# A change to a kernel

A Trainium2 kernel in raw Bass. Each change is traced through the code before it is run; then its result is given, and at the end why.

## The inputs

From the reference program:

~~~python
D_MODEL = 1024
BATCH = 1
SEQ = 1024
DEPTH = 1
DEC_BATCH = 8
DEC_SEQ = 8
PAST_LEN = 2048
PAGE_SIZE = 128
HEAD_DIM = 64
MLA_HEADS = 8
MLA_Q_RANK = 256
MLA_KV_RANK = 128
MLA_NOPE = 64
MLA_ROPE = 32
MLA_V = 64
DIL_HEADS = 8
DIL_PAIRS = ((128, 1), (512, 4), (2048, 16))
MAX_WINDOW = 2048
D_MIX = MLA_HEADS * MLA_V + DIL_HEADS * HEAD_DIM
IN_COLS = MLA_Q_RANK + MLA_KV_RANK + MLA_ROPE + 3 * DIL_HEADS * HEAD_DIM
D_FF = 2816
CONV_W = 3
ROPE_THETA = 10000.0
EPS = 1e-6
Q_BLOCK = 128
NEG = -1e30
MLA_SCALE = (MLA_NOPE + MLA_ROPE) ** -0.5
DIL_SCALE = HEAD_DIM ** -0.5
kernel_name = "hymba_mla_dilated_swa_convffn_step"
_drawn_inputs = setup_inputs
def setup_inputs(seed: int = 0) -> dict:
    key = jax.random.key(seed)
    ks = jax.random.split(key, 32)
    f32 = jnp.float32
    def nrm(k, shape, scale):
        return jax.random.normal(k, shape, f32) * scale
    def gain(k, shape):
        return 1.0 + 0.05 * jax.random.normal(k, shape, f32)
    n_pages = PAST_LEN // PAGE_SIZE
    n_pool = (DEC_BATCH * n_pages * 5) // 4
    w_buf = min(MAX_WINDOW, PAST_LEN)
    page_table = jax.random.permutation(ks[0], n_pool)[:DEC_BATCH * n_pages].reshape(DEC_BATCH, n_pages).astype(jnp.int32)
    return {
        "x_prompt": nrm(ks[1], (BATCH, SEQ, D_MODEL), 1.0),
        "x_sample": nrm(ks[2], (DEC_BATCH, DEC_SEQ, D_MODEL), 1.0),
        "cache_kv_latent": nrm(ks[3], (DEPTH, n_pool, PAGE_SIZE, MLA_KV_RANK), 1.0),
        "cache_k_rope": nrm(ks[4], (DEPTH, n_pool, PAGE_SIZE, MLA_ROPE), 1.0),
        "state_win_k": nrm(ks[5], (DEPTH, DEC_BATCH, w_buf, DIL_HEADS, HEAD_DIM), 1.0),
        "state_win_v": nrm(ks[6], (DEPTH, DEC_BATCH, w_buf, DIL_HEADS, HEAD_DIM), 1.0),
        "state_ffn_conv": nrm(ks[7], (DEPTH, DEC_BATCH, CONV_W - 1, D_FF), 1.0),
        "page_table": page_table,
        "g_attn": gain(ks[8], (DEPTH, D_MODEL)),
        "w_in": nrm(ks[9], (DEPTH, D_MODEL, IN_COLS), D_MODEL ** -0.5),
        "g_q_a": gain(ks[10], (DEPTH, MLA_Q_RANK)),
        "w_q_b": nrm(ks[11], (DEPTH, MLA_Q_RANK, MLA_HEADS * (MLA_NOPE + MLA_ROPE)), MLA_Q_RANK ** -0.5),
        "g_kv_a": gain(ks[12], (DEPTH, MLA_KV_RANK)),
        "w_uk": nrm(ks[13], (DEPTH, MLA_KV_RANK, MLA_HEADS * MLA_NOPE), MLA_KV_RANK ** -0.5),
        "w_uv": nrm(ks[14], (DEPTH, MLA_KV_RANK, MLA_HEADS * MLA_V), MLA_KV_RANK ** -0.5),
        "w_out": nrm(ks[15], (DEPTH, D_MIX, D_MODEL), D_MIX ** -0.5),
        "g_ffn": gain(ks[16], (DEPTH, D_MODEL)),
        "w_gate": nrm(ks[17], (DEPTH, D_MODEL, D_FF), D_MODEL ** -0.5),
        "w_up": nrm(ks[18], (DEPTH, D_MODEL, D_FF), D_MODEL ** -0.5),
        "conv_w": nrm(ks[19], (DEPTH, CONV_W, D_FF), CONV_W ** -0.5),
        "conv_b": nrm(ks[20], (DEPTH, D_FF), 0.01),
        "w_down": nrm(ks[21], (DEPTH, D_FF, D_MODEL), D_FF ** -0.5),
        "g_final": gain(ks[22], (D_MODEL,)),
    }
def setup_inputs(seed=0):
    import zlib
    import numpy as np
    out = dict(_drawn_inputs(seed))
    spreads = {}
    factors = {'cache_k_rope': 3.695, 'g_q_a': 8.0, 'conv_b': 8.0}
    for name, (base, spread) in spreads.items():
        noise = np.random.default_rng([zlib.crc32(name.encode()), seed]).standard_normal(out[name].shape)
        drawn = base * np.exp(spread * noise) if base else spread * noise
        out[name] = __import__('jax').numpy.asarray(drawn.astype(out[name].dtype))
    for name, factor in factors.items():
        out[name] = (out[name] * factor).astype(out[name].dtype)
    return out
~~~

## The kernel

This version passes the check below. Parts that the changes do not touch are left out, as marked.

~~~python
import concourse.bass as bass
from concourse import mybir
from contextlib import ExitStack
import numpy as np
F32 = mybir.dt.float32
F32R = mybir.dt.float32r
I32 = mybir.dt.int32
ALU = mybir.AluOpType
ACT = mybir.ActivationFunctionType
AX = mybir.AxisListType
P = 128
D_MODEL = 1024
SEQ = 1024
DEC_B = 8
DEC_T = 8
PAST = 2048
# ... lines 17 to 28 left out
HUGE = 3e38
# ... lines 30 to 34 left out
NT = PT + 1
NS = DEC_B * DEC_T
TOK = SEQ + NS
KC = D_MODEL // P
# ... lines 39 to 93 left out
class Step:
    last = False
    def __init__(self, n, half, odd):
        self.n, self.half, self.odd = n, half, odd
        self.first = isinstance(n, int) and n == 0
        self.second = isinstance(n, int) and n == 1
# ... lines 100 to 102 left out
    def of(n):
        step = Step(n, n // 2, n % 2)
        if n:
            step.back = Step.of(n - 1)
        return step
def staged(eng, prep, main, count=NT, lead=None):
    turns = (count - 2) // 2
    if lead is None:
        prep(Step.of(0))
        prep(Step.of(1))
    else:
        lead()
    main(Step.of(0))
    with eng.Fori(0, turns) as it:
        for u in range(2):
            here = Step(it * 2 + (1 + u), it + u, (1 + u) % 2)
            ahead = Step(it * 2 + (2 + u), it + 1, u)
            ahead.back = here
            prep(ahead)
            main(here)
    for n in range(2 * turns + 1, count):
        here, ahead = Step.of(n), Step.of(n + 1)
        here.last = n == count - 1
        if not here.last:
            ahead.last = n + 1 == count - 1
            prep(ahead)
        main(here)
def project(nc, sem, io):
    ctx = ExitStack()
    with ctx:
# ... lines 133 to 162 left out
        xms, xrs, cms, crs, half, eps = (st[:, a:b] for a, b in ((0, 1), (1, 2), (2, 4), (4, 6), (6, 8), (8, 10)))
# ... lines 164 to 166 left out
        S = {n: sem(n) for n in (
            "p_const wload0 wload1 wload2 wload3 xload0 xload1 rload0 rload1 w_hi w_lo p_half x_ms x_eps x_rs xn_ok xT_ps xT_hi xT_lo "
            "z0_ps z1_ps z2_ps z3_ps c_ms c_eps c_rs cn_ok cT_ps cT_hi cT_lo kr_a kr_ok d_a dq_ok dk_ok dv_ok "
            "q_ps q_nope q_a q_ok kv_ps k_nope k_rope v_ok "
            "o_c o_kr o_dq o_dk o_dv o_q o_k o_v sink").split()}
# ... lines 172 to 195 left out
        def _(sp):
            def load_x(t, src, rows=P):
                sp.dma_start(x[t.odd][0:rows, :], src).then_inc(S[f"xload{t.odd}"], 16)
            def load_rot(t, src, rows=P):
                sp.dma_start(rot[t.odd][0:rows, :], src).then_inc(S[f"rload{t.odd}"], 16)
            def load_w(n):
                if n >= SLOTS:
                    sp.wait_ge(S["w_lo"], n - SLOTS + 1)
# ... lines 204 to 263 left out
        def _(pool):
            nc.gpsimd.memset(half, -0.5).then_inc(S["p_half"], 1)
            nc.gpsimd.memset(eps, EPS).then_inc(S["p_half"], 1)
            pool.wait_ge(S["p_half"], 2)
            def rows_root(t):
                pool.wait_ge(S["x_ms"], t.n + 1)
                nc.gpsimd.tensor_tensor(xms, xms, eps[:, 0:1], ALU.add).then_inc(S["x_eps"], 1)
                pool.wait_ge(S["x_eps"], t.n + 1)
                nc.gpsimd.tensor_tensor(xrs, xms, half[:, 0:1], ALU.pow).then_inc(S["x_rs"], 1)
            def main(t):
                pool.wait_ge(S["c_ms"], t.n + 1)
                nc.gpsimd.tensor_tensor(cms, cms, eps, ALU.add).then_inc(S["c_eps"], 1)
# ... lines 276 to 279 left out
            def lead():
                rows_root(Step.of(0))
                rows_root(Step.of(1))
            staged(pool, lambda t: None, main, lead=lead)
        @block.scalar
        def _(act):
            def weights(a, b):
                for n in range(a, b):
                    act.wait_ge(S[f"wload{n % SLOTS}"], 16 * (n // SLOTS + 1))
                    nc.scalar.copy(flat(loads[n][1], n), slot(n)).then_inc(S["w_hi"], 1)
            def square(t):
                act.wait_ge(S[f"xload{t.odd}"], t.half * 16 + 16)
# ... lines 292 to 296 left out
            def prep(t):
                for i in range(2):
# ... lines 299 to 301 left out
                    nc.scalar.copy(xT_h[t.odd][:, 4 * i:4 * i + 4, :], xp[i][:]).then_inc(S["xT_hi"], 1)
            def main(t):
# ... lines 304 to 340 left out
            def lead():
                square(Step.of(0))
                weights(0, 4)
                prep(Step.of(0))
                weights(4, 8)
                square(Step.of(1))
                prep(Step.of(1))
                weights(8, len(loads))
            staged(act, prep, main, lead=lead)
        @block.vector
        def _(dve):
            def weights(a, b):
                for n in range(a, b):
                    dve.wait_ge(S["w_hi"], n + 1)
                    nc.vector.tensor_tensor(flat(loads[n][2], n), slot(n), flat(loads[n][1], n).bitcast(F32),
                                            ALU.subtract).then_inc(S["w_lo"], 1)
# ... lines 357 to 362 left out
            def prep(t):
# ... lines 364 to 379 left out
            def main(t):
# ... lines 381 to 391 left out
                dve.wait_ge(S[f"rload{t.odd}"], t.half * 16 + 16)
# ... lines 393 to 413 left out
            def lead():
                normalize(Step.of(0))
                weights(0, 4)
                prep(Step.of(0))
                weights(4, 8)
                normalize(Step.of(1))
                prep(Step.of(1))
                weights(8, len(loads))
            staged(dve, prep, main, lead=lead)
        @block.tensor
        def _(pe):
            def prep(t):
                if t.first:
                    pe.wait_ge(S["p_const"], 64)
                pe.wait_ge(S["xn_ok"], t.n + 1)
                for i in range(2):
                    if not t.first:
# ... lines 431 to 443 left out
            def group(t, g):
                c0, n = GROUPS[g]
                if t.first:
                    pe.wait_ge(S["w_lo"], need[g])
# ... lines 448 to 450 left out
                product(zp[g][:, 0:n], [(xT_h[t.odd][:, k, :], xT_l[t.odd][:, k, :], win_h[:, k, c0:c0 + n],
                                         win_l[:, k, c0:c0 + n]) for k in range(KC)], f"z{g}_ps")
            def main(t):
# ... lines 454 to 457 left out
                if not t.first:
# ... lines 459 to 464 left out
                if t.first:
                    pe.wait_ge(S["w_lo"], need["q"])
# ... lines 467 to 471 left out
                if t.first:
                    pe.wait_ge(S["w_lo"], need["kv"])
# ... lines 474 to 476 left out
            staged(pe, prep, main)
class Ring:
    def __init__(self, nc, sem, ps, tag, count):
        self.banks = [ps(f"{tag}_bank{i}", [P, 512]) for i in range(count)]
        self.S = {n: sem(f"{tag}_{n}") for n in ("bank_ps", "bank_hi", "bank_d", "bank_a")}
        self.use, self.by, self.free, self.high = {}, [], {}, {}
    def plan(self, turns, sides):
        used = {eng: [(e, sides[i].bank_use(e)) for i, e in turns[eng] if sides[i].bank_use(e)]
                for eng in ("tensor", "scalar", "vector")}
        self.by = [e for e, _ in used["tensor"]]
        self.use = {e: u for u, e in enumerate(self.by)}
        self.high = {e: n + 1 for n, e in enumerate(e for e, kind in used["scalar"] if kind == "hd")}
        self.free = {e: ("bank_a", n + 1) for n, e in enumerate(e for e, kind in used["scalar"] if kind == "a")}
        self.free |= {e: ("bank_d", n + 1) for n, e in enumerate(e for e, kind in used["vector"] if kind != "a")}
# ... lines 491 to 506 left out
class PromptSide:
    def __init__(self, nc, sem, sb, ps, io, kind, ring):
        self.nc, self.io, self.kind, self.ring = nc, io, kind, ring
# ... lines 510 to 530 left out
        self.S = {n: sem(t(n)) for n in (
            "table q_in0 q_in1 k_in0 k_in1 v_in k_lo k_ok v_hi v_lo neg_go exp recip norm o_ps o_a o_d o_out0 o_out1 sink").split()}
# ... lines 533 to 539 left out
    def plan(self):
        E = self.events = []
        def prep(n, what, f):
            for h in self.heads():
                E.append((("prep", n, what, h, f), 0.45))
# ... lines 545 to 550 left out
        prep(0, 0, 0)
        prep(0, 1, 0)
# ... lines 553 to 558 left out
        for k in range(self.STEPS):
# ... lines 560 to 566 left out
            if s == 0:
                if n:
                    pass
                else:
                    prep(0, 0, 1)
                prep(n, 1, 1)
# ... lines 573 to 576 left out
            if s == 5 and more:
                prep(n + 1, 0, 0)
                E.append((("split_v", n + 1), 0))
            if s == 6 and more:
                prep(n + 1, 1, 0)
# ... lines 582 to 592 left out
            if s == 7 and more:
                prep(n + 1, 0, 1)
# ... lines 595 to 598 left out
        for e, _ in E:
            if e[0] == "prep" and e[2] == 1:
# ... lines 601 to 603 left out
    def bank_use(self, e):
        return {"prep": "hd", "score": "d", "turn": "hd"}.get(e[0])
    def sync(self, sp, e):
        S, io, nc = self.S, self.io, self.nc
        what = e[0]
        if what in ("load_qk", "load_v"):
            n = e[1]
            rows = lambda ap: ap.rearrange("(j p) c -> p j c", p=P)
            c = slice(n * 2 * self.d, (n + 1) * 2 * self.d)
            cv = slice(n * 2 * HD, (n + 1) * 2 * HD)
            q, k, v = self.src
            if what == "load_qk":
                if n:
                    self.ring.ready(sp, ("prep", n - 1, 1, self.heads()[-1], 1))
                for f in range(2):
                    j = slice(4 * f, 4 * f + 4)
# ... lines 620 to 628 left out
        elif what == "store":
# ... lines 630 to 632 left out
            sp.dma_start(io["s_o"][self.row0 + n, :, f * 512:(f + 1) * 512], self.ot[:, f * 512:(f + 1) * 512])\
# ... lines 634 to 638 left out
        S, nc = self.S, self.nc
# ... lines 640 to 657 left out
    def scalar(self, act, e):
        S, R, nc = self.S, self.ring.S, self.nc
        if e[0] == "prep":
            _, n, what, h, f = e
            cols = slice(f * 512, f * 512 + 512)
# ... lines 663 to 666 left out
            if self.kind == 0:
                nc.scalar.copy(hi[0:QK, h, cols], bank[0:QK]).then_inc(R["bank_hi"], 1)
            else:
                for j in range(2):
                    src = bank[j * HD:(j + 1) * HD]
                    if what == 1:
                        nc.scalar.copy(self.kl[HD:P, j, cols], src).then_inc(S["sink"], 1)
                    nc.scalar.copy(hi[0:HD, j, cols], src).then_inc((S["sink"], R["bank_hi"])[j], 1)
        elif e[0] == "swap":
            _, n, f = e
            cols = slice(f * 512, f * 512 + 512)
            self.ring.done(act, ("prep", n, 1, 0, f))
            nc.scalar.copy(self.kl[0:HD, :, cols], self.kh[HD:P, :, cols]).then_inc(S["k_ok"], 1)
# ... lines 680 to 702 left out
    def vector(self, dve, e):
        S, R, nc = self.S, self.ring.S, self.nc
        if e[0] == "prep":
            _, n, what, h, f = e
            cols = slice(f * 512, f * 512 + 512)
            hi, lo, bank = (self.qh, self.kh)[what], (self.ql, self.kl)[what], self.ring.hi(dve, e)
            if self.kind == 0:
                nc.vector.tensor_tensor(lo[0:QK, h, cols], bank[0:QK], hi[0:QK, h, cols].bitcast(F32),
                                        ALU.subtract).then_inc(R["bank_d"], 1)
                return
            for j in range(2):
                nc.vector.tensor_tensor(hi[HD:P, j, cols], bank[j * HD:(j + 1) * HD],
                                        hi[0:HD, j, cols].bitcast(F32), ALU.subtract)\
# ... lines 716 to 755 left out
    def tensor(self, pe, e):
        S, R, nc = self.S, self.ring.S, self.nc
        if e[0] == "prep":
# ... lines 759 to 768 left out
        elif e[0] == "score":
            _, k, h, c = e
            n, s = divmod(k, PT)
            rows = slice(s * P, (s + 1) * P)
            c0, w = self.chunks(s)[c]
            cols = slice(c0, c0 + w)
            out = self.ring.take(pe, e)[:, 0:w]
            if s % 4 == 0 and h == 0 and c == 0:
                for what in range(2):
                    self.ring.done(pe, ("prep", n, what, self.heads()[-1], s // 4))
                if self.kind == 1:
                    pe.wait_ge(S["k_ok"], self.k_units["prep", n, 1, 0, s // 4])
            if self.kind == 0:
                r, terms = slice(0, QK), ((self.qh, self.kh), (self.qh, self.kl), (self.ql, self.kh))
            else:
                r, terms = slice(0, P), ((self.qh, self.kh), (self.qh, self.kl))
            for i, (x, y) in enumerate(terms):
                last = nc.tensor.matmul(out, x[r, h, rows], y[r, h, cols], start=(i == 0), stop=(i == len(terms) - 1))
# ... lines 787 to 797 left out
        elif e[0] == "value":
# ... lines 799 to 806 left out
            for u in range(self.units[s]):
                self.ring.done(pe, ("turn", k, u))
                for kb in range(2 * u, min(2 * u + 2, s + 1)):
                    for i, (x, y) in enumerate(((vh, self.ph), (vh, self.pl), (vl, self.ph))):
# ... lines 811 to 813 left out
class LatentSide:
    def __init__(self, nc, sem, sb, ps, io, prompt):
        self.nc, self.io = nc, io
# ... lines 817 to 847 left out
        self.S = {n: sem("m_" + n) for n in (
            "pages const q_in w_in new_in c_new0 c_new1 c_new2 qn_ok q3_h q3_l w_h w_l rw3_h rw3_l pre_h "
            "r3_h r3_l c_hi cs neg_go turn_go exp recip stored").split()}
# ... lines 851 to 857 left out
    def plan(self):
        B = DEC_B
        E = self.events = []
        early = self.early = [("setup",), ("load", 0, 0), ("load", 0, 1), ("load", 0, 2), ("load", 0, 3), ("pre_uk",), ("pre_qn",), ("pre_qr",), ("pre_new",),
                              ("pre_lat", 0), ("pre_lat", 1), ("rows", 0)]
        early += [("load", 1, i) for i in range(4)]
        for g in range(4 * B + 6):
            b, h = divmod(g, 4)
            if h == 3 and b + 2 < B:
                E.append((("load", b + 2, 0), 0))
            if h < 3 and 1 <= b and b + 1 < B:
                E.append((("load", b + 1, h + 1), 0))
# ... lines 870 to 899 left out
    def half(self, b):
        return slice(b % 2 * NS, b % 2 * NS + NS)
    def sync(self, sp, e):
        S, io = self.S, self.io
        if e[0] == "setup":
# ... lines 905 to 910 left out
            for i in range(2):
                sp.dma_start(self.fresh[i * NS:(i + 1) * NS, :], io["fresh"]).then_inc(S["const"], 16)
                sp.dma_start(self.fold[i * NS:(i + 1) * NS, :], io["ident"][0:NS, 0:NS]).then_inc(S["const"], 16)
            sp.wait_ge(S["pages"], 16)
        elif e[0] == "load":
# ... lines 916 to 936 left out
        elif e[0] == "final":
            self.ring.done(sp, e)
            sp.dma_start(io["s_o"].rearrange("k p t -> p k t")[:, 0:PAIRS, SEQ:TOK], self.oT[:]).then_inc(S["stored"], 16)
# ... lines 940 to 942 left out
        S, nc = self.S, self.nc
# ... lines 944 to 977 left out
        S, R, nc = self.S, self.ring.S, self.nc
# ... lines 979 to 1045 left out
    def vector(self, dve, e):
        S, R, nc = self.S, self.ring.S, self.nc
# ... lines 1048 to 1073 left out
        elif k in ("s", "s_new"):
# ... lines 1075 to 1077 left out
            if k == "s":
                src, tab, cols = bank[rows, :], self.zero[rows, 0:512], slice(512 * h, 512 * h + 512)
            else:
                src, tab, cols = bank[rows, 0:DEC_T], self.fresh[rows, :], slice(PAST, PAST + DEC_T)
            if e == ("s_new", 0):
                dve.wait_ge(S["const"], 64)
# ... lines 1084 to 1087 left out
            low, at = HUGE, 0
            if k == "s":
                self.ring.done(dve, ("s", e[1] - 1) if h else ("s_new", b))
                low, at = self.st[rows, h:h + 1], h + 1
            dve.sem_inc(S["neg_go"])
            nc.vector.tensor_tensor_reduce(out=self.pr[rows, cols], in0=src, in1=tab, scale=-MLA_SCALE, scalar=low,
                                           op0=ALU.add, op1=ALU.min, accum_out=self.st[rows, at:at + 1]).then_inc(R["bank_d"], 1)
# ... lines 1095 to 1108 left out
        elif k == "fold":
            b = e[1]
            t = slice(b * DEC_T, (b + 1) * DEC_T)
# ... lines 1112 to 1114 left out
    def tensor(self, pe, e):
        S, R, nc = self.S, self.ring.S, self.nc
        k = e[0]
        def product(out, terms):
            for i, (a, b) in enumerate(terms):
# ... lines 1120 to 1145 left out
        elif k == "pre_lat":
# ... lines 1147 to 1149 left out
            row = slice(j * HD, (j + 1) * HD)
# ... lines 1151 to 1169 left out
        elif k in ("s", "s_new"):
            b = e[1] // 4 if k == "s" else e[1]
            pair = slice(b - b % 2, b - b % 2 + 2)
# ... lines 1173 to 1180 left out
            else:
# ... lines 1182 to 1186 left out
                t = slice(b * DEC_T, (b + 1) * DEC_T)
                x, xl, y, out = self.cwT_h[:, t], self.cwT_l[:, t], self.rwT[:, t], bank[:, 0:DEC_T]
                product(out, ((qh, x), (qh, xl), (ql, x), (qr, y))).then_inc(R["bank_ps"], 1)
        elif k in ("p", "p_new"):
# ... lines 1191 to 1195 left out
            if k == "p":
                for j in range(8):
                    at = (8 * e[2] + j) * P
                    last = nc.tensor.transpose(bank[:, j * NS:(j + 1) * NS], self.pr[rows, at:at + P], one)
# ... lines 1200 to 1210 left out
        elif k == "fold":
            b = e[1]
            self.ring.done(pe, ("o", b))
            if b == 0:
                pe.wait_ge(S["const"], 64)
            product(bank[:, 0:NS], [(self.oe[:, i * P:(i + 1) * P], self.fold[:]) for i in range(2)])\
                .then_inc(R["bank_ps"], 1)
        elif k == "final":
            self.ring.done(pe, ("fold", DEC_B - 1))
            pe.wait_ge(S["w_l"], 1)
            for h in range(HEADS):
                cols = slice(h // 2 * P, h // 2 * P + P)
                last = product(bank[:, h * NS:(h + 1) * NS], ((self.wuv_h[:, cols], self.ol_h[:, h]),
                                                                (self.wuv_h[:, cols], self.ol_l[:, h]),
                                                                (self.wuv_l[:, cols], self.ol_h[:, h])))
            last.then_inc(R["bank_ps"], 1)
def weave(sides, spans):
    timed = []
    for i, (side, (a, b)) in enumerate(zip(sides, spans)):
        for n, e in enumerate(side.early if i else ()):
# ... lines 1231 to 1236 left out
def turns_of(order, later):
    return {eng: [x for _, x in sorted(((n + later.get(eng, {}).get((x[0], x[1][0]), 0), x) for n, x in enumerate(order)),
                                       key=lambda at: at[0])]
            for eng in ("sync", "gpsimd", "scalar", "vector", "tensor")}
LATENT_LATER = {
    "gpsimd": {(0, "over"): 8, (0, "split_v"): 11},
    "scalar": {(0, "exp"): 1, (0, "out"): 4, (0, "prep"): -1, (0, "turn"): -2, (1, "cT"): 2, (1, "exp"): 5,
        (1, "final"): 8, (1, "p"): -1, (1, "pre_qr"): 8, (1, "pre_uk"): -3, (1, "setup"): 5},
    "vector": {(0, "out"): -1, (0, "prep"): 1, (0, "score"): -1, (1, "cT"): 4, (1, "fold"): 3, (1, "p"): 1,
        (1, "s"): 2, (1, "s_new"): 1, (1, "setup"): 9},
    "tensor": {(0, "prep"): -1, (0, "turn"): -2, (1, "cT"): 2, (1, "final"): 5, (1, "fold"): 1, (1, "o"): -1,
        (1, "p"): 3},
}
DILATED_LATER = {
    "gpsimd": {(1, "v_split"): -15},
    "scalar": {(0, "exp"): 3, (0, "out"): 4, (0, "prep"): -3, (0, "swap"): 5, (1, "exp"): 3, (1, "fold"): 2,
        (1, "k_turn"): -1, (1, "q_block"): -4},
    "vector": {(0, "over"): -3, (0, "score"): -1, (1, "pre"): 3, (1, "score"): 1, (1, "value"): 2},
    "tensor": {(0, "prep"): -5, (0, "turn"): -2, (0, "value"): 2, (1, "k_turn"): -1, (1, "score"): 1},
# ... lines 1256 to 1289 left out
class WindowSide:
    def __init__(self, nc, sem, sb, ps, io, prompt):
        self.nc, self.io = nc, io
# ... lines 1293 to 1311 left out
        self.S = {n: sem("w_" + n) for n in (
            "const q_in k_in0 k_in1 k_in2 k_new0 k_new1 k_new2 v_in0 v_in1 v_new0 v_new1 pads neg_go turn_go "
            "qb s_ps s_free exp recip v_hi v_ok o_ps o_ok stored").split()}
        self.plan()
    KEYS = ((96, 96, 96, 96), (96 + DEC_T, 96, 96, 96), (P, P, P, P))
    AT = (0, 384, 776)
# ... lines 1318 to 1349 left out
    def half(self, b):
        return slice(b % 2 * NS, b % 2 * NS + NS)
# ... lines 1352 to 1361 left out
    def sync(self, sp, e):
        S, io = self.S, self.io
        if e[0] == "setup":
            sp.dma_start(self.q[:], io["s_dq"][SEQ:TOK, :]).then_inc(S["q_in"], 16)
        elif e[0] == "pre":
            for i in range(2):
                sp.dma_start(self.window[i * NS:(i + 1) * NS, :], io["window"]).then_inc(S["const"], 16)
                sp.dma_start(self.own[i * NS:(i + 1) * NS, :], io["own"]).then_inc(S["const"], 16)
            sp.dma_start(self.fold[:], io["fold"]).then_inc(S["const"], 16)
# ... lines 1371 to 1380 left out
        elif e[0] == "final":
            self.ring.done(sp, ("fold", DEC_B - 1))
            sp.dma_start(io["s_o"].rearrange("k p t -> p k t")[:, PAIRS:, SEQ:TOK], self.oT[:]).then_inc(S["stored"], 16)
# ... lines 1384 to 1386 left out
        S, nc = self.S, self.nc
# ... lines 1388 to 1406 left out
    def scalar(self, act, e):
        S, R, nc = self.S, self.ring.S, self.nc
# ... lines 1409 to 1411 left out
        elif e[0] == "q_block":
# ... lines 1413 to 1418 left out
            for qb, qT in ((self.qb_h[b % 2], self.qT_h), (self.qb_l[b % 2], self.qT_l)):
                block = qb[:, b % 2 * NS:].rearrange("p (i n) -> p i n", i=PAIRS)
                for i in range(2):
                    r = slice(i * HD, (i + 1) * HD)
# ... lines 1423 to 1436 left out
        elif e[0] == "p_turn":
# ... lines 1438 to 1440 left out
            t, n, r = ((slice(0, 8), 8, FAR_ROWS + DEC_T), (slice(8, 12), 4, P))[i]
# ... lines 1442 to 1447 left out
    def vector(self, dve, e):
        S, R, nc = self.S, self.ring.S, self.nc
# ... lines 1450 to 1459 left out
        elif e[0] == "score":
# ... lines 1461 to 1466 left out
            cols = slice(self.AT[u], self.AT[u] + w)
            dve.wait_ge(S["s_ps"], g + 1)
            if g == 3:
                dve.wait_ge(S["const"], 80)
# ... lines 1471 to 1477 left out
            nc.vector.tensor_tensor_reduce(
                out=self.pr[rows, cols], in0=self.SC[rows, 0:w], in1=self.window[rows, cols], scale=-DIL_SCALE,
                scalar=low, op0=ALU.add, op1=ALU.min, accum_out=self.st[rows, u:u + 1]).then_inc(S["s_free"], 1)
        elif e[0] == "p_turn":
# ... lines 1482 to 1488 left out
            t, n, r = ((slice(0, 8), 8, FAR_ROWS + DEC_T), (slice(8, 12), 4, P))[i]
# ... lines 1490 to 1501 left out
    def tensor(self, pe, e):
        S, R, nc = self.S, self.ring.S, self.nc
# ... lines 1504 to 1510 left out
        elif e[0] == "k_turn":
# ... lines 1512 to 1518 left out
            at = 0
            for t, n in enumerate(self.KEYS[u]):
                last = nc.tensor.transpose(bank[:, at:at + n], self.k[m % 3][0:n, t, i * P:(i + 1) * P], self.ident[0:n, 0:n])
                at += n
            last.then_inc(R["bank_ps"], 1)
        elif e[0] == "score":
# ... lines 1525 to 1533 left out
            x = slice(i * P, (i + 1) * P)
            qh, ql = self.qb_h[b % 2], self.qb_l[b % 2]
            for n, (a, k) in enumerate(((qh, self.kT_h), (qh, self.kT_l), (ql, self.kT_h))):
# ... lines 1537 to 1539 left out
        elif e[0] == "p_turn":
# ... lines 1541 to 1544 left out
            for t in range((8, 4)[i]):
                u = 2 if i else t // 4
                at = self.AT[u] + sum(self.KEYS[u][:t % 4])
                n = P if i else FAR_ROWS + DEC_T
                last = nc.tensor.transpose(bank[0:n, t * NS:(t + 1) * NS], self.pr[rows, at:at + n], self.ident[rows, rows])
            last.then_inc(R["bank_ps"], 1)
        elif e[0] == "value":
# ... lines 1552 to 1557 left out
            for t, n in enumerate(self.KEYS[u]):
# ... lines 1559 to 1573 left out
        ps = lambda n, s: ctx.enter_context(nc.psum_tensor(n, s, F32))
        ring = Ring(nc, sem, ps, "l", 5)
        prompt = PromptSide(nc, sem, sb, ps, io, 1, ring)
        sample = WindowSide(nc, sem, sb, ps, io, prompt)
        sides = (prompt, sample)
        turns = turns_of(weave(sides, ((0, 1), (0.04, 0.97))), DILATED_LATER)
        ring.plan(turns, sides)
        block = ctx.enter_context(nc.Block())
        @block.sync
        def _(sp):
            for i, e in turns["sync"]:
                sides[i].sync(sp, e)
            for side in sides:
                side.sync_end(sp)
        @block.gpsimd
        def _(pool):
            for i, e in turns["gpsimd"]:
                sides[i].gpsimd(pool, e)
        @block.scalar
        def _(act):
            for i, e in turns["scalar"]:
                sides[i].scalar(act, e)
        @block.vector
        def _(dve):
            for i, e in turns["vector"]:
                sides[i].vector(dve, e)
        @block.tensor
        def _(pe):
            for i, e in turns["tensor"]:
                sides[i].tensor(pe, e)
def output_projection(nc, sem, io):
    acc, hT_h, hT_l = io["acc"], io["hT_h"], io["hT_l"]
    ctx = ExitStack()
    with ctx:
        sb = lambda n, s, d=F32: ctx.enter_context(nc.sbuf_tensor(n, s, d))
        ps = lambda n, s: ctx.enter_context(nc.psum_tensor(n, s, F32))
        wh = sb("o_wh", [P, KC, D_MODEL], F32R)
        wl = sb("o_wl", [P, KC, D_MODEL], F32R)
# ... lines 1612 to 1617 stand in the diff
        ident = io["ident_sb"]
        st = sb("o_st", [P, 4])
        ms, rs, half, eps = (st[:, i:i + 1] for i in range(4))
        mp = [ps(f"o_m{i}", [P, D_MODEL]) for i in range(2)]
        xp = [ps(f"o_x{i}", [P, 4, P]) for i in range(2)]
        S = {n: sem("o_" + n) for n in (
            "const x_in w_in0 w_in1 w_in2 w_in3 w_in4 w_in5 w_in6 w_in7 t_in w_hi w_lo t_hi t_lo m_ps h_ok ms eps rs hn_ok x_ps x_hi x_lo c_half pad").split()}
        ends = lambda t: isinstance(t.n, int) and t.n > NT - 3
        block = ctx.enter_context(nc.Block())
        @block.sync
# ... lines 1628 to 1642 stand in the diff
                load(Step(n, None, None), bass.ds(n * P, P), P)
            load(Step.of(PT), slice(SEQ, TOK), NS)
        @block.gpsimd
        def _(pool):
            nc.gpsimd.memset(half, -0.5).then_inc(S["c_half"], 1)
            nc.gpsimd.memset(eps, EPS).then_inc(S["c_half"], 1)
            pool.wait_ge(S["c_half"], 2)
            def main(t):
                pool.wait_ge(S["ms"], t.n + 1)
                nc.gpsimd.tensor_tensor(ms, ms, eps, ALU.add).then_inc(S["eps"], 1)
                pool.wait_ge(S["eps"], t.n + 1)
                nc.gpsimd.tensor_tensor(rs, ms, half, ALU.pow).then_inc(S["rs"], 1)
            main(Step.of(0))
            with pool.Fori(1, NT) as n:
                main(Step(n, None, None))
        @block.scalar
        def _(act):
            def split(t):
# ... lines 1661 to 1667 stand in the diff
                    act.wait_ge(S["x_ps"], t.n * 2)
                    act.wait_ge(S["rs"], t.n)
                nc.scalar.activation(hn, acc[:, bass.ds(t.n, 1), :].rearrange("p a d -> p (a d)"), ACT.Square,
                                     scale=D_MODEL ** -0.5, accum_out=ms).then_inc(S["ms"], 1)
                if not ends(t):
                    split(t.after_next())
                for i in range(2):
                    act.wait_ge(S["x_ps"], t.n * 2 + (i + 1))
                    n = P if not t.last else NS
# ... lines 1677 to 1693 stand in the diff
                    dve.wait_ge(S["x_in"], 32)
                    dve.wait_ge(S["const"], 16)
                    dve.wait_ge(S["pad"], 1)
                dve.wait_ge(S["m_ps"], t.n + 1)
                h = acc[:, bass.ds(t.n, 1), :].rearrange("p a d -> p (a d)")
                nc.vector.tensor_tensor(h, mp[t.odd][:], h, ALU.add).then_inc(S["h_ok"], 1)
                dve.wait_ge(S["rs"], t.n + 1)
                nc.vector.scalar_tensor_tensor(out=hn, in0=h, scalar=rs, in1=g[:], op0=ALU.mult,
                                               op1=ALU.mult).then_inc(S["hn_ok"], 1)
                if not ends(t):
                    split(t.after_next())
                for i in range(2):
                    dve.wait_ge(S["x_hi"], t.n * 2 + (i + 1))
                    n = P if not t.last else NS
                    cols = bass.ds(t.n * P, n)
                    nc.vector.tensor_tensor(hT_l[:, 4 * i:4 * i + 4, cols], xp[i][:, :, 0:n],
                                            hT_h[:, 4 * i:4 * i + 4, cols].bitcast(F32),
# ... lines 1711 to 1737 stand in the diff
                    if not t.first:
                        pe.wait_ge(S["x_lo"], t.n * 2 - (1 - i))
# ... lines 1740 to 1746 stand in the diff
    COEF = DEC_B * (CONV_W - 1) + CONV_W + 1
    LASTS = (DEC_B + 1) * (CONV_W - 1)
    ITER = FC // 2
    MAIN = 832
    REST, SAMPLE = TOK - MAIN, SEQ - MAIN
    ctx = ExitStack()
    with ctx:
        sb = lambda n, s, d=F32: ctx.enter_context(nc.sbuf_tensor(n, s, d))
        ps = lambda n, s: ctx.enter_context(nc.psum_tensor(n, s, F32))
        w_raw = {n: sb(f"f_{n}raw", [P, KC, P]) for n in "gu"}
        w_hi = {n: sb(f"f_{n}h", [P, KC, P], F32R) for n in "gu"}
        w_lo = {n: sb(f"f_{n}l", [P, KC, P], F32R) for n in "gu"}
        d_raw = sb("f_draw", [P, 2, D_MODEL])
        d_hi = sb("f_dh", [P, 2, D_MODEL], F32R)
        d_lo = sb("f_dl", [P, 2, D_MODEL], F32R)
        a_hi = sb("f_ah", [P, 2, PAD], F32R)
        a_lo = sb("f_al", [P, 2, PAD], F32R)
        gc = sb("f_gc", [P, TOK])
        sg = sb("f_sg", [P, TOK])
        gx = sb("f_gx", [P, DEC_B, DEC_T + CONV_W - 1])
        rows = sb("f_rows", [COEF, D_FF])
        coef = sb("f_coef", [P, FC, COEF])
        lasts = sb("f_lasts", [P, FC, LASTS])
        g = sb("f_g", [P, D_MODEL])
        ident = io["ident_sb"]
        st = sb("f_st", [P, 2 * NT + 2])
        ms, rs = ([st[:, a * NT + t:a * NT + t + 1] for t in range(NT)] for a in range(2))
        half, eps = st[:, 2 * NT:2 * NT + 1], st[:, 2 * NT + 1:2 * NT + 2]
        gp, up = ps("f_gp", [P, SEQ]), ps("f_up", [P, SEQ])
        gsp, usp = ps("f_gsp", [P, 512]), ps("f_usp", [P, 512])
        dp = [ps(f"f_dp{i}", [P, 512]) for i in range(2)]
        S = {n: sem("f_" + n) for n in (
            "const rows g_in u_in d_in g_hi u_hi d_hi g_lo u_lo d_lo g_ps u_ps d_ps coef_ps coef copied gx_ok tap1 conv "
            "conv_s1 conv_s silu mul_s mul a_hi a_lo d_add pad c_half ms eps rs y_ok out out0 out1 last_ps last_ev sink").split()}
        DT = NT * 2
        block = ctx.enter_context(nc.Block())
        taps = DEC_B * (CONV_W - 1)
        def sweep(eng, first, body, end, tail):
            first(0)
# ... lines 1786 to 1790 left out
        def _(sp):
            wsrc = {"g": io["w_gate"].rearrange("(k p) n -> p k n", p=P), "u": io["w_up"].rearrange("(k p) n -> p k n", p=P)}
            def load(n, f, start=False):
                if not start:
                    sp.wait_ge(S[n + "_lo"], f)
                sp.dma_start(w_raw[n][:], wsrc[n][:, :, bass.ds(f * P, P)]).then_inc(S[n + "_in"], 16)
# ... lines 1797 to 1801 left out
            load("g", 0, True)
            load("u", 0, True)
            sp.dma_start(g[:], io["g_final"].partition_broadcast(P)).then_inc(S["const"], 16)
# ... lines 1805 to 1807 left out
            def body(i, start=False):
                load("g", i * 2 + 1)
                load("u", i * 2 + 1)
                load_d(i, start)
                load("g", i * 2 + 2)
                load("u", i * 2 + 2)
            def end(i):
                load("g", i * 2 + 1)
                load("u", i * 2 + 1)
# ... lines 1817 to 1830 left out
        def _(pool):
            nc.gpsimd.memset(half, -0.5).then_inc(S["c_half"], 1)
            nc.gpsimd.memset(eps, EPS).then_inc(S["c_half"], 1)
            for c in range(2):
                for a in (a_hi, a_lo):
                    nc.gpsimd.memset(a[:, c, TOK:PAD].bitcast(F32), 0.0).then_inc(S["pad"], 1)
            def split(n, f):
                pool.wait_ge(S[n + "_hi"], f + 1)
                nc.gpsimd.tensor_tensor(w_lo[n][:], w_raw[n][:], w_hi[n][:].bitcast(F32), ALU.subtract)\
                    .then_inc(S[n + "_lo"], 1)
# ... lines 1841 to 1848 left out
            def body(i):
                split("g", i * 2 + 1)
                split("u", i * 2 + 1)
                split_d(i)
                move(i)
                split("g", i * 2 + 2)
                split("u", i * 2 + 2)
            def first(i):
                split("g", 0)
                split("u", 0)
                body(0)
            def end(i):
                split("g", i * 2 + 1)
                split("u", i * 2 + 1)
                split_d(i)
            def tail(i):
                for t in range(NT):
                    pool.wait_ge(S["ms"], t + 1)
                    nc.gpsimd.tensor_tensor(ms[t], ms[t], eps, ALU.add).then_inc(S["eps"], 1)
                    pool.wait_ge(S["eps"], t + 1)
                    nc.gpsimd.tensor_tensor(rs[t], ms[t], half, ALU.pow).then_inc(S["rs"], 1)
            sweep(pool, first, body, end, tail)
        @block.scalar
        def _(act):
            def high(n, f):
                act.wait_ge(S[n + "_in"], f * 16 + 16)
                nc.scalar.copy(w_hi[n][:], w_raw[n][:]).then_inc(S[n + "_hi"], 1)
# ... lines 1876 to 1911 left out
            def first(i):
# ... lines 1913 to 1925 left out
            def tail(i):
                for t in range(NT):
# ... lines 1928 to 1930 left out
                    nc.scalar.activation((gc, sg)[t % 2][:, 0:D_MODEL], acc[:, t, :], ACT.Square, scale=D_MODEL ** -0.5,
                                         accum_out=ms[t]).then_inc(S["ms"], 1)
# ... lines 1933 to 1938 left out
            sweep(act, first, body, end, tail)
        @block.vector
        def _(dve):
# ... lines 1942 to 1949 left out
            def chunk(i, c, down):
# ... lines 1951 to 1955 left out
                for w, d, s in ((w1, 1, "tap1"), (w0, 2, "conv")):
                    if s == "conv":
                        dve.wait_ge(S["tap1"], f + 1)
                    for src, at, n, done in ((gp, d, MAIN, "sink"), (gsp, MAIN + d, SAMPLE - d, s)):
                        y = gc[:, at:at + n]
# ... lines 1961 to 1984 left out
            def tail(i):
                def last(t):
                    dve.wait_ge(S["rs"], t + 1)
                    nc.vector.scalar_tensor_tensor(out=(gc, sg)[t % 2][:, 0:D_MODEL], in0=acc[:, t, :], scalar=rs[t],
# ... lines 1989 to 1993 left out
            dve.wait_ge(S["const"], 16)
            sweep(dve, pair(False), pair(True), pair(True), tail)
        @block.tensor
        def _(pe):
            def product(n, f):
# ... lines 1999 to 2004 left out
                for k in range(KC):
                    for i, (w, x) in enumerate(((w_hi, hT_h), (w_hi, hT_l), (w_lo, hT_h))):
                        s, e = k == 0 and i == 0, k == KC - 1 and i == 2
# ... lines 2008 to 2011 left out
            def down(i):
                pe.wait_ge(S["a_lo"], i * 2)
                pe.wait_ge(S["d_lo"], i)
                for t in range(NT):
                    for h in range(2):
# ... lines 2017 to 2019 left out
                        for c in range(2):
                            for j, (a, w) in enumerate(((a_hi, d_hi), (a_hi, d_lo), (a_lo, d_hi))):
# ... lines 2022 to 2025 left out
            def first(i):
                pe.wait_ge(S["const"], 16)
                pe.wait_ge(S["rows"], 48)
                pe.wait_ge(S["pad"], 4)
# ... lines 2030 to 2054 left out
            first(0)
# ... lines 2056 to 2061 left out
def hybrid_decoder_step(nc, io):
    with ExitStack() as ctx:
        io = {**io, "ident_sb": ctx.enter_context(nc.sbuf_tensor("ident_sb", [P, P], F32)), "moved": ctx.enter_context(nc.semaphore("moved")), "moves": 16 * 2 * MOVES}
        for phase in PHASES:
            if phase is output_projection:
                io["acc"] = ctx.enter_context(nc.sbuf_tensor("acc", [P, NT, D_MODEL], F32))
                for n in ("hT_h", "hT_l"):
                    io[n] = ctx.enter_context(nc.sbuf_tensor(n, [P, KC, TOK], F32R))
# ... lines 2070 to 2104 left out
_SCRATCH = {
    "s_dq": (TOK, HW), "s_q": (TOK, HEADS * QK), "s_k": (SEQ, HEADS * QK), "s_v": (SEQ, HW),
    "s_o": (KC, P, TOK),
# ... lines 2108 to 2114 left out
    arrays, io = {}, {}
# ... lines 2116 to 2119 left out
        io[name] = ap.rearrange(_VIEWS[name]) if name in _VIEWS else ap
    for name, shape in _OUTS:
        ap = nc.dram_tensor(f"out_{name}", shape, F32, kind="ExternalOutput").ap()
        io[name] = ap.rearrange(_VIEWS[name])
    for name, shape in _SCRATCH.items():
        io[name] = nc.dram_tensor(f"scratch_{name}", shape, F32, kind="Internal").ap()
# ... lines 2126 to 2128 left out
~~~

## The check

Each version is built for the chip and then run in the instruction-level simulator with its race detector on. The run must end, and the outputs must be finite and agree with the reference within bounds. A version can fail by a data race, a semaphore race, a deadlock, NaN or inf, wrong values, a read of memory that it has not written, or a refusal by the build. The simulator fills memory that was never written with NaN and refuses most reads of bytes that still belong to an earlier tile. The race detector takes semaphore waits and drains, with what follows from them, as order. Queue order serves between TensorE's matmuls and transposes, except in the row-tile case below; on another engine it does not order a compute instruction's write after an earlier compute instruction's read, whatever the distance. It also counts as data races, when nothing orders them, two engines on one PSUM bank and 32-partition quadrant, reads included; two matmuls from different row tiles of one tiling mode into one bank and quadrant; and two Pool instructions in which different Q7 cores both read or both write the same 16 partitions, the cores being counted from each operand's start partition. A wait on an engine's compute instruction covers its earlier compute instructions. Most reads of SBUF or PSUM bytes last written under another tensor's name are refused, padding included.

## Change 1, to the kernel above

~~~diff
--- before.py
+++ after.py
@@ -1612,6 +1612,7 @@
         work = sb("o_work", [P, 2, D_MODEL])
         stage = work[:, 0, :].rearrange("p (k t) -> p k t", k=KC)
         hn = work[:, 1, :]
+        second = hn.rearrange("p (k t) -> p k t", k=KC)
         oT_h = [sb(f"o_th{i}", [P, KC, P], F32R) for i in range(2)]
         oT_l = [sb(f"o_tl{i}", [P, KC, P], F32R) for i in range(2)]
         g = sb("o_g", [P, D_MODEL])
@@ -1628,15 +1629,15 @@
         def _(sp):
             w = io["w_out"].rearrange("(k p) n -> p k n", p=P)
             def load(t, cols, n):
-                if not t.first:
+                if not t.first and not t.second:
                     sp.wait_ge(S["t_lo"], t.n)
-                sp.dma_start(stage[:, :, 0:n], io["s_o"].rearrange("k p t -> p k t")[:, :, cols]).then_inc(S["t_in"], 16)
+                sp.dma_start((second if t.second else stage)[:, :, 0:n], io["s_o"].rearrange("k p t -> p k t")[:, :, cols]).then_inc(S["t_in"], 16)
             load(Step.of(0), slice(0, P), P)
+            load(Step.of(1), slice(P, 2 * P), P)
             for k in range(KC):
                 sp.dma_start(acc[:, k, :], w[:, k, :]).then_inc(S[f"w_in{k}"], 16)
             sp.dma_start(g[:], io["g_ffn"].partition_broadcast(P)).then_inc(S["const"], 16)
             sp.dma_start(acc[0:NS, PT, :], io["x_sample"]).then_inc(S["x_in"], 16)
-            load(Step.of(1), slice(P, 2 * P), P)
             sp.wait_ge(S["w_lo"], KC)
             sp.dma_start(acc[:, 0:PT, :], io["x_prompt"].rearrange("(t p) d -> p t d", p=P)).then_inc(S["x_in"], 16)
             with sp.Fori(2, PT) as n:
@@ -1661,7 +1662,7 @@
                 act.wait_ge(S["t_in"], t.n * 16 + 16)
                 if not t.first and not t.second:
                     act.wait_ge(S["m_ps"], t.n - 1)
-                nc.scalar.copy(oT_h[t.odd][:], stage).then_inc(S["t_hi"], 1)
+                nc.scalar.copy(oT_h[t.odd][:], second if t.second else stage).then_inc(S["t_hi"], 1)
             def main(t):
                 act.wait_ge(S["h_ok"], t.n + 1)
                 if not t.first:
@@ -1677,17 +1678,17 @@
                     nc.scalar.copy(hT_h[:, 4 * i:4 * i + 4, bass.ds(t.n * P, n)], xp[i][:, :, 0:n]).then_inc(S["x_hi"], 1)
             def lead():
                 split(Step.of(0))
+                split(Step.of(1))
                 for k in range(KC):
                     act.wait_ge(S[f"w_in{k}"], 16)
                     nc.scalar.copy(wh[:, k, :], acc[:, k, :]).then_inc(S["w_hi"], 1)
-                split(Step.of(1))
             staged(act, lambda t: None, main, lead=lead)
         @block.vector
         def _(dve):
             nc.vector.memset(acc[NS:P, PT, :], 0.0).then_inc(S["pad"], 1)
             def split(t):
                 dve.wait_ge(S["t_hi"], t.n + 1)
-                nc.vector.tensor_tensor(oT_l[t.odd][:], stage, oT_h[t.odd][:].bitcast(F32),
+                nc.vector.tensor_tensor(oT_l[t.odd][:], second if t.second else stage, oT_h[t.odd][:].bitcast(F32),
                                         ALU.subtract).then_inc(S["t_lo"], 1)
             def main(t):
                 if t.first:
@@ -1711,27 +1712,41 @@
                                             ALU.subtract).then_inc(S["x_lo"], 1)
             def lead():
                 split(Step.of(0))
+                split(Step.of(1))
                 for k in range(KC):
                     dve.wait_ge(S["w_hi"], k + 1)
                     nc.vector.tensor_tensor(wl[:, k, :], acc[:, k, :], wh[:, k, :].bitcast(F32),
                                             ALU.subtract).then_inc(S["w_lo"], 1)
-                split(Step.of(1))
             staged(dve, lambda t: None, main, lead=lead)
         @block.tensor
         def _(pe):
+            def part(t, k, c):
+                cols = slice(c * 512, c * 512 + 512)
+                for i, (a, b) in enumerate(((oT_h, wh), (oT_h, wl), (oT_l, wh))):
+                    last = nc.tensor.matmul(mp[t.odd][:, cols], a[t.odd][:, k, :], b[:, k, cols],
+                                            start=(k == 0 and i == 0), stop=(k == KC - 1 and i == 2))
+                return last
             def prep(t):
                 pe.wait_ge(S["t_lo"], t.n + 1)
-                if not t.first and not t.second:
-                    pe.wait_ge(S["h_ok"], t.n - 1)
+                pe.wait_ge(S["h_ok"], t.n - 1)
                 for c in range(2):
-                    cols = slice(c * 512, c * 512 + 512)
                     for k in range(KC):
-                        if t.first and c == 0:
+                        last = part(t, k, c)
+                last.then_inc(S["m_ps"], 1)
+            LAG = 3
+            def lead():
+                for k in range(KC + LAG):
+                    for t, at in ((Step.of(0), k), (Step.of(1), k - LAG)):
+                        if not 0 <= at < KC:
+                            continue
+                        if at == 0:
+                            pe.wait_ge(S["t_lo"], t.n + 1)
+                        if t.first:
                             pe.wait_ge(S["w_lo"], k + 1)
-                        for i, (a, b) in enumerate(((oT_h, wh), (oT_h, wl), (oT_l, wh))):
-                            last = nc.tensor.matmul(mp[t.odd][:, cols], a[t.odd][:, k, :], b[:, k, cols],
-                                                    start=(k == 0 and i == 0), stop=(k == KC - 1 and i == 2))
-                last.then_inc(S["m_ps"], 1)
+                        for c in range(2):
+                            last = part(t, at, c)
+                        if at == KC - 1:
+                            last.then_inc(S["m_ps"], 1)
             def main(t):
                 pe.wait_ge(S["hn_ok"], t.n + 1)
                 for i in range(2):
@@ -1740,7 +1755,7 @@
                     for k in range(4):
                         last = nc.tensor.transpose(xp[i][:, k, :], hn[:, (4 * i + k) * P:(4 * i + k + 1) * P], ident[:])
                     last.then_inc(S["x_ps"], 1)
-            staged(pe, prep, main)
+            staged(pe, prep, main, lead=lead)
 def gated_mlp(nc, sem, io):
     acc, hT_h, hT_l = io["acc"], io["hT_h"], io["hT_l"]
     PAD = NT * P
~~~

### Trace

1. The diff, hunk by hunk.
- Hunk 1 adds `second`, a `[P, KC, P]` view of `work[:, 1, :]`, the same bytes as `hn`. It takes no new space.
- Hunk 2 (SP): the `t_lo` wait is dropped for tile 1. Tile 1 loads into `second`, and its load moves directly behind tile 0's. Semaphore `t_in`.
- Hunk 3 (ACT): `split` copies from `second` for tile 1. Semaphore `t_hi`.
- Hunk 4 (ACT lead and DVE `split`): `split(Step.of(1))` moves ahead of the weights on ACT, and DVE subtracts from `second`.
- Hunk 5 (DVE lead, PE): the DVE split moves as well. PE gets `part`, a `prep` with an unconditional `h_ok` wait, and a `lead` that interleaves tiles 0 and 1 over `mp[0]` and `mp[1]` with `LAG = 3`.
- Hunk 6: `staged(pe, prep, main, lead=lead)`.

2. View and tile selection. 1024 columns are 8 x 128, so `second` has the shape of `stage`. `second` on a Step is set by `isinstance(n, int) and n == 1`. In the SP loop `Step(n, None, None)` has a register value, so `t.second` is False and loads 2 to 7 go to `stage`. `Step.of(PT)` has n = 8, also `stage`. SP, ACT and DVE choose through the same attribute, so tile 1 is `second` on all three. This closes.

3. Reuse of `stage`. Load 0 fills it. Load 2 waits `t_lo >= 2`, and DVE's increments 1 and 2 follow its splits of tiles 0 and 1. The DVE split waited on `t_hi`, so ACT's copy of tile 0 is covered too. Load 3 waits `t_lo >= 3`, after tile 2's split, and load 8 waits `t_lo >= 8`. Overwriting `stage` is ordered.

4. Reuse of `second`, which is `hn`. Does `Square` in ACT `main(0)` write it before tile 1 has been split? ACT first runs `act.wait_ge(S["h_ok"], t.n + 1)`. DVE issues the `h_ok` add in `main(0)`, after `split(Step.of(1))` in its lead, and a wait on an engine's compute instruction covers its earlier compute instructions. That DVE split waited `t_hi >= 2`, so ACT's own read is ordered as well. The next writer of `hn`, DVE's `scalar_tensor_tensor`, comes later still. This closes on the `h_ok` wait.

5. The loads' arrival. Before, load 1 ran `sp.wait_ge(S["t_lo"], t.n)` with n = 1. DVE could raise `t_lo` to 1 only after ACT's copy, and ACT's copy waited `t_in >= 16`. Load 1 was thus issued only after load 0's full 16 had been counted and used. After the change SP runs:
`load(Step.of(0), slice(0, P), P)`
`load(Step.of(1), slice(P, 2 * P), P)`
Neither waits. Both carry `.then_inc(S["t_in"], 16)`, so both are in flight on one semaphore.

6. Who reads that semaphore? ACT's `split(0)` runs `act.wait_ge(S["t_in"], t.n * 16 + 16)`, that is `t_in >= 16`. By the Trainium skill's DMA: Bandwidth & Descriptors page, a DMA's 16 is made of increments from engines that finish independently, and when two DMAs in flight share one semaphore, early completions of the later one can fill the count. For instance, 10 increments from load 0 and 6 from load 1 give 16 while part of `stage` is still in flight. Does issue on one SP queue save it? The same page says that completion is not FIFO per issuing engine and that two DMAs through the same engine are not ordered. Does a later wait save it? The copy from `stage` comes directly after the `>= 16` wait; `t_in >= 32` is asked for only by `split(1)`, after that copy was issued. So the wait of 16 can be met by different increments. This suspicion stays open and is a fault.

7. Does other code on the page count several DMAs on one semaphore with a partial wait? `x_in` gets two DMAs but is waited at 32, their sum. The eight weight slices have `w_in0` to `w_in7`, and the projection's double-buffered loads use `xload0`/`xload1` by parity. `t_in` was single because the `t_lo` wait kept one load in flight, and that wait is now gone for tile 1. The later loads stay sound: load 2 waits `t_lo >= 2`, which implies that `t_in >= 32` was met, and each following load waits likewise.

8. ACT and DVE order, for a deadlock. SP issues both loads and the weights without waiting. ACT needs `t_in` 16, then 32, then `w_in0` to `w_in7`. DVE needs `t_hi` 1, 2 and then `w_hi` 1 to 8. `split(1)` has no `m_ps` wait, through `not t.second`. SP waits `w_lo >= 8`, then issues `x_prompt`. No cycle.

9. PE lead by hand. k = 0: tile 0, `t_lo >= 1`, `w_lo >= 1`, both column halves. k = 3: tile 0 slice 3 with `w_lo >= 4`; tile 1 slice 0 with `t_lo >= 2`. k = 7: tile 0 slice 7 with `w_lo >= 8`, `m_ps` to 1; tile 1 slice 4. k = 10: tile 1 slice 7, `m_ps` to 2. Each of tile 1's slices is three behind a slice already waited for, so `wh` and `wl` are ready.

10. Accumulation groups. `mp[i]` is 4 KiB per partition, two banks, one per 512-column half. Four groups are open together, but in four different banks. The PSUM page clears written bits per 2 KiB bank and quadrant, so each `start` touches only its own group. DVE may read `mp[0]` after `m_ps >= 1` while PE writes `mp[1]`: different banks. This closes.

11. PE `prep` in steady state. The first call is for n = 2 and waits `h_ok >= 1`, which is the DVE read of `mp[0]` for tile 0. n = 8 waits `h_ok >= 7`, tile 6, same parity. With `lead` given, `staged` does not call `prep` for 0 and 1. ACT's `split(2)` waits `m_ps >= 1` before overwriting `oT_h[0]`, and tile 0's products are covered. DVE's write of `oT_l[0]` follows through `t_hi`.

12. Weighing. Views, buffer reuse, PSUM groups and counts all close. The open fault is in the program order itself: two unordered DMAs increment `t_in`, and `t_in >= 16` lies between their totals. On the chip it could also let ACT read `stage` early, but the root and the first thing met is the ambiguous wait. The forecast is a semaphore race on `t_in` at ACT's first split.

Verdict before the run: it fails with a semaphore race (chance of passing: 7 in 100).

### Result

The version failed with a semaphore race.

~~~text
SemaphoreRace: Activation (I-14871) waits for semaphore $127 o_t_in >= 16, which can be met by SP (I-14817) (incremented it to 16) and also by SP (I-14818) (incremented it to 32): on hardware the wait may pass after either.
~~~

## Trying a fix

Step 6 found this fault. SP I-14817 and I-14818 are the loads of tiles 0 and 1, both counted on o_t_in ($127). Activation I-14871 is `split(0)` asking for 16. Tile 1 needs its own semaphore, and the later waits must drop its 16.

~~~diff
--- before.py
+++ after.py
@@ -1623,5 +1623,5 @@
         xp = [ps(f"o_x{i}", [P, 4, P]) for i in range(2)]
         S = {n: sem("o_" + n) for n in (
-            "const x_in w_in0 w_in1 w_in2 w_in3 w_in4 w_in5 w_in6 w_in7 t_in w_hi w_lo t_hi t_lo m_ps h_ok ms eps rs hn_ok x_ps x_hi x_lo c_half pad").split()}
+            "const x_in w_in0 w_in1 w_in2 w_in3 w_in4 w_in5 w_in6 w_in7 t_in t_in1 w_hi w_lo t_hi t_lo m_ps h_ok ms eps rs hn_ok x_ps x_hi x_lo c_half pad").split()}
         ends = lambda t: isinstance(t.n, int) and t.n > NT - 3
         block = ctx.enter_context(nc.Block())
@@ -1632,5 +1632,5 @@
                 if not t.first and not t.second:
                     sp.wait_ge(S["t_lo"], t.n)
-                sp.dma_start((second if t.second else stage)[:, :, 0:n], io["s_o"].rearrange("k p t -> p k t")[:, :, cols]).then_inc(S["t_in"], 16)
+                sp.dma_start((second if t.second else stage)[:, :, 0:n], io["s_o"].rearrange("k p t -> p k t")[:, :, cols]).then_inc(S["t_in1" if t.second else "t_in"], 16)
             load(Step.of(0), slice(0, P), P)
             load(Step.of(1), slice(P, 2 * P), P)
@@ -1660,5 +1660,5 @@
         def _(act):
             def split(t):
-                act.wait_ge(S["t_in"], t.n * 16 + 16)
+                act.wait_ge(S["t_in1" if t.second else "t_in"], 16 if t.first or t.second else t.n * 16)
                 if not t.first and not t.second:
                     act.wait_ge(S["m_ps"], t.n - 1)
~~~

Each of the first two loads now has its own count of 16. Load 2 still waits `t_lo >= 2`, and brings `t_in` to 32, which `split(2)` asks for; tile 8 brings it to 128, also `t.n * 16`. One more semaphore is taken, and the total is not printed, so a small risk remains. A later fault hidden by the first is possible, but buffer reuse and the PE order close in the trace. Chance of passing: 88 in 100.

The patched version passed the check.

The run confirms that the separate counts cure the race and that the build takes one semaphore more; the patched version was not run on a chip. The recount for tiles 2 to 8 takes `t.after_next()` to be the step two tiles ahead; its definition is not among the printed lines. Both opening loads may still be in flight together, so no overlap or part of the change is given up. The cause's "Tile 1 needs its own semaphore" is too strong: asking for 32 in `split(0)` would also remove the ambiguity, but would hold tile 0 for both loads.

## Why change 1 failed

The deciding rule is the message's, and the Trainium skill's page "DMA: Bandwidth & Descriptors" backs it: the engines of a DMA add to its count independently, so two DMAs in flight on one semaphore can fill each other's count. Before the change, `sp.wait_ge(S["t_lo"], t.n)` kept load 1 back until load 0 had been counted and used. By that page a chip would be harmed too: ACT could copy part of `stage` before load 0 has landed. Not run.

The trace in hindsight. The forecast before the first run was right. Step 6 decided it, and step 5 correctly named the protection that the earlier kernel had.

Step 9 has a false sentence: "Each of tile 1's slices is three behind a slice already waited for". That holds for slices 0 to 4, at k = 3 to 7. Slices 5, 6 and 7 run at k = 8, 9 and 10, after the last wait, `w_lo >= 8`, and are two, one and zero behind slice 7. Every slice is still covered, so the step's conclusion stands.

The patched version keeps the use of `second`, the moved splits and the interleaved PE `lead`. Its pass bears out, under the simulator, the conclusions of steps 2 to 4 and 8 to 11.

To carry over. When a change lets a second DMA start before the first has been waited for, check whether both increment one semaphore and whether any wait asks for less than their sum; if so, either give the second its own semaphore and recount the later waits on the old one, or let that wait ask for the sum, which holds its engine until both DMAs have landed. A wait for less than the sum is safe where the second DMA's increments are ordered after that wait, or after the increments that it counts.
